# A change to a kernel

A Trainium2 kernel in raw Bass for eight cores. Each change is traced through the code before it is run; then its result is given, and at the end why.

## The inputs

From the reference program:

~~~python
D_MODEL = 1024
BATCH = 8
SEQ = 2048
DEPTH = 1
DEC_BATCH = 128
DEC_SEQ = 8
D_CONV = 512
CONV_WIDTH = 31
HG_HEADS = 4
HG_DK = 128
HG_DV = 128
D_HGRN = HG_HEADS * HG_DK
MEM_HEADS = 4
MEM_HEAD_DIM = 128
D_MEM = MEM_HEADS * MEM_HEAD_DIM
N_MEM = 256
N_BRANCH = 3
D_FF = -(-(8 * D_MODEL) // (3 * 256)) * 256
CHUNK = 32
EPS = 1e-6
D_IN = 2 * D_CONV + 4 * D_HGRN + D_MEM + N_BRANCH * D_MODEL
def setup_inputs(seed: int = 0) -> dict:
    key = jax.random.key(seed)
    ks = iter(jax.random.split(key, 32))
    def nrm(shape, scale):
        return jax.random.normal(next(ks), shape, jnp.float32) * scale
    def gain(shape):
        return 1.0 + nrm(shape, 0.02)
    return {
        'x_prompt': nrm((BATCH, SEQ, D_MODEL), 1.0),
        'x_sample': nrm((DEC_BATCH, DEC_SEQ, D_MODEL), 1.0),
        'mem_prompt': nrm((BATCH, N_MEM, D_MODEL), 1.0),
        'state_conv': nrm((DEPTH, DEC_BATCH, CONV_WIDTH - 1, D_CONV), 0.5),
        'state_hgrn': nrm((DEPTH, DEC_BATCH, HG_HEADS, HG_DK, HG_DV), 0.3),
        'cache_mem_k': nrm((DEPTH, DEC_BATCH, N_MEM, MEM_HEADS, MEM_HEAD_DIM), 1.0),
        'cache_mem_v': nrm((DEPTH, DEC_BATCH, N_MEM, MEM_HEADS, MEM_HEAD_DIM), 1.0),
        'norm_pre_mix': gain((DEPTH, D_MODEL)),
        'norm_post_mix': gain((DEPTH, D_MODEL)),
        'norm_pre_ffn': gain((DEPTH, D_MODEL)),
        'norm_post_ffn': gain((DEPTH, D_MODEL)),
        'w_in': nrm((DEPTH, D_MODEL, D_IN), D_MODEL ** -0.5),
        'conv_w': nrm((DEPTH, CONV_WIDTH, D_CONV), CONV_WIDTH ** -0.5),
        'conv_b': nrm((DEPTH, D_CONV), 0.02),
        'conv_ln_g': gain((DEPTH, D_CONV)),
        'conv_ln_b': nrm((DEPTH, D_CONV), 0.02),
        'w_conv_out': nrm((DEPTH, D_CONV, D_MODEL), D_CONV ** -0.5),
        'hg_lb_logits': nrm((DEPTH + 1, D_HGRN), 0.5),
        'hg_norm_g': gain((DEPTH, HG_DV)),
        'w_hg_out': nrm((DEPTH, D_HGRN, D_MODEL), D_HGRN ** -0.5),
        'mem_norm_g': gain((DEPTH, D_MODEL)),
        'w_mem_kv': nrm((DEPTH, D_MODEL, 2 * D_MEM), D_MODEL ** -0.5),
        'w_mem_out': nrm((DEPTH, D_MEM, D_MODEL), D_MEM ** -0.5),
        'w_out': nrm((DEPTH, D_MODEL, D_MODEL), D_MODEL ** -0.5),
        'w_ffn_gate': nrm((DEPTH, D_MODEL, D_FF), D_MODEL ** -0.5),
        'w_ffn_up': nrm((DEPTH, D_MODEL, D_FF), D_MODEL ** -0.5),
        'w_ffn_down': nrm((DEPTH, D_FF, D_MODEL), D_FF ** -0.5),
    }
~~~

## The kernel

This version passes the check below. Parts that the changes do not touch are left out, as marked.

~~~python
from contextlib import ExitStack
import numpy as np
import ml_dtypes
import concourse.bass as bass
import concourse.mybir as mybir
from concourse.bass_utils import run_bass_kernel_spmd
F32 = mybir.dt.float32
BF16 = mybir.dt.bfloat16
AF = mybir.ActivationFunctionType
ALU = mybir.AluOpType
AX = mybir.AxisListType
EPS = 1e-6
# ... lines 13 to 15 left out
O_SLICE, O_OUT, O_FGU, O_FD, N_LATE = 0, 36864, 45056, 90112, 112640
FCW = [512] * 5 + [256]
O_PIECE = [O_FGU + 8192 * i for i in range(6)]
SCALE = 128 ** -0.5
KB = 1024
# ... lines 21 to 23 left out
    def up(self, *ev):
        self.n += self.step
        self.seen[(self.name,) + ev] = self.n
        return self.sem, self.step
    def at(self, *ev):
        return self.sem, (self.known[(self.name,) + ev] if self.known else self.step)
class Group:
    def __init__(self, gi, name, kind, tiles):
        self.gi, self.name, self.kind, self.tiles = gi, name, kind, tiles
        self.W = 128 * len(tiles)
GROUPS = [Group(g, "p%d" % g, "p", list(range(4 * g, 4 * g + 4))) for g in range(4)] + [Group(4, "s", "s", [16])]
SG = GROUPS[4]
def build_program(known):
    nc = bass.Bass("TRN2", target_bir_lowering=False)
    seen = {}
    def din(name, shape, dt=F32):
        return nc.dram_tensor(name, list(shape), dt, kind="ExternalInput").ap()
    def dout(name, shape, dt=F32):
        return nc.dram_tensor(name, list(shape), dt, kind="ExternalOutput").ap()
    def dint(name, shape, dt=BF16):
        return nc.dram_tensor(name, list(shape), dt, kind="Internal").ap()
# ... lines 45 to 53 left out
    w_late = din("w_late", [128, N_LATE])
# ... lines 55 to 70 left out
    b_late = dint("b_late", [128, N_LATE])
# ... lines 72 to 78 left out
    with st:
        def sb(name, shape, dt):
            return st.enter_context(nc.sbuf_tensor(name, list(shape), dt))
        def counter(name, step=1):
            return Count(st.enter_context(nc.semaphore(name)), name, step, known, seen)
        AR = sb("arena", [128, 190 * 512], BF16)
# ... lines 85 to 106 left out
        Q = [st.enter_context(nc.psum_tensor("Q%d" % i, [128, 1024], F32)) for i in range(4)]
        def bank(b):
            return Q[b // 2][:, 512 * (b % 2):512 * (b % 2) + 512]
        def rb(off, *shape):
            n = int(np.prod(shape))
            v = AR[:, int(off) // 2:int(off) // 2 + n]
            return v if len(shape) == 1 else v.rearrange("p (a b) -> p a b", b=shape[1])
# ... lines 114 to 117 left out
        def obank(G):
            return bank(6 if G.kind == "p" else 0)
# ... lines 120 to 128 left out
        def page(base, G, h):
            return rf((108 + 8 * base) * KB + 2048 * h, 512) if G.kind == "p" else rf((108 + 2 * base) * KB + 512 * h, 128)
# ... lines 131 to 136 left out
        def HG(G, tt):
            return rf(124 * KB + 2048 * tt, 512) if G.kind == "p" else rf(112 * KB, 512)
# ... lines 139 to 142 left out
        def LF(G, n):
            return rf(71.5 * KB + 2048 * n, 512) if G.kind == "p" else Fp(G, n)
        def LK(G, n):
            return rf(79.5 * KB + 2048 * n, 512) if G.kind == "p" else Kp(G, n)
        def ln_mean(G):
            return LK(G, 1) if G.kind == "p" else Pp(G, 0)
        def ln_var(G):
            return LK(G, 2) if G.kind == "p" else Pp(G, 1)
# ... lines 151 to 164 left out
        def omT(G):
            return rb(161 * KB, 4, 512) if G.kind == "p" else rb(162 * KB, 4, 128)
# ... lines 167 to 180 left out
            return rf(180 * KB + 4 * KB * i, 1024)
        hb = rb(188 * KB, 1024)
        Vs = [rb(56 * KB, 8, 512), rb(116 * KB, 8, 512)]
        KTs = [rb((72 + 8 * i) * KB, 16, 256) for i in range(2)]
        sconvf = rf(180 * KB, 4, 480)
        S0b = [rb((96 + 2 * i) * KB, 8, 128) for i in range(2)]
        S0f = [rf((116 + 4 * i) * KB, 8, 128) for i in range(8)]
        qms = rb(174 * KB, 512)
        pns = rb(176 * KB, 1024)
        phs = rf(169 * KB, 4, 256)
        wmk, wmv, memT = rb(73 * KB, 8, 512), rb(100 * KB, 8, 512), rb(81 * KB, 8, 256)
        gMem = rf(173 * KB, 1024)
        def kvp(i):
            return rf((173, 175, 177, 85)[i] * KB, 512)
        def w2off(d):
            return (9 * d if d < 6 else 114 + 9 * (d - 6)) * KB
        def wg2(d, br, k):
            return rb(w2off(d), 24, 128)[:, 8 * br + k, :]
        def wbo(d, br, j):
            return rb(w2off(d) + 6 * KB, 12, 128)[:, 4 * br + j, :]
        wo2 = rb(132 * KB, 8, 1024)
        def hT2(G):
            return rb((56 if G.gi % 2 else 180) * KB, 8, G.W)
        def br2(G, b):
            return rb((72 + 4 * b if G.gi % 2 else (64, 68, 88)[b]) * KB, 4, G.W)
        def mT(G):
            return rb(92 * KB + 8 * KB * (G.gi % 2), 8, G.W)
        def th2(i):
            return rf(164 * KB + 2048 * i, 512)
        def acc2(i):
            return rf(172 * KB + 2048 * i, 512)
# ... lines 212 to 217 stand in the diff
            return rb(156 * KB if G.kind == "p" else 188 * KB, 8, G.W)
        fgo = [0, 16, 32, 72, 88, 104]
        def wfg(i):
            return rb(fgo[i] * KB, 8, FCW[i])
        def wfu(i):
            return rb(fgo[i] * KB + FCW[i] * 16, 8, FCW[i])
        wfd = rb(112 * KB, 22, 1024)
        def act3(j):
            return rb(156 * KB + KB * j, 512)
        def h2T(G):
            return rb(56 * KB + 8 * KB * (G.gi % 2), 8, G.W)
        def sg3(i):
            return rf((182 + 2 * i) * KB, 512)
        x3 = [rf(48 * KB, 1024), rf(52 * KB, 1024)]
        tmp3 = rf(178 * KB, 1024)
        junk3 = rb(186 * KB, 1024)
        consts_in = counter("consts_in", 16)
        vec_in = counter("vec_in", 16)
        gain_in = counter("gain_in", 16)
        wkv_in = counter("wkv_in", 16)
        w1_in = {nm: counter("w1_" + nm, 16) for nm in W1}
        bf_done = {nm: counter("bf_" + nm, 16) for nm in ("mix", "cache", "ffn")}
        x_in = [counter("x_in%d" % i, 16) for i in range(2)]
        kv_out = counter("kv_out", 16)
        hT_out = counter("hT_out", 16)
        br_out = [counter("br_out%d" % i, 16) for i in range(3)]
        conv_out = counter("conv_out", 16)
        sconv_in = counter("sconv_in", 16)
        sconv_out = counter("sconv_out", 16)
        s0f_in = [counter("s0f_in%d" % i, 16) for i in range(8)]
        s_out = [counter("s_out%d" % i, 16) for i in range(8)]
# ... lines 249 to 256 left out
        h2_out = counter("h2_out", 16)
        w3_in = [counter("w3_in%d" % i, 16) for i in range(6)]
# ... lines 259 to 262 left out
        tr_done = counter("tr_done")
        proj_done = counter("proj_done")
# ... lines 265 to 273 left out
        ss_ready = counter("ss_ready")
# ... lines 275 to 314 left out
        act_ready = counter("act_ready")
# ... lines 316 to 343 left out
        def next_tiles(G):
            return GROUPS[G.gi + 1].tiles if G.gi < 4 else []
        def tensor_program(pe):
# ... lines 347 to 356 left out
            def norm_T(n):
# ... lines 358 to 362 left out
                ins.then_inc(*tr_done.up("h", n))
# ... lines 364 to 368 left out
            ins.then_inc(*tr_done.up("vec"))
            held[0] = setup_act.at("vec")
            def memory_kv():
                pe.wait_ge(*wkv_in.at(1, 3))
                pe.wait_ge(*hT_ready.at("m1"))
                for mt in range(2):
                    for e, wv in ((0, wmk), (1, wmv)):
                        b = (4, 5, 6, 3)[2 * mt + e]
                        take(b)
                        mm(bank(b), [(memT[:, k, 128 * mt:128 * mt + 128], wv[:, k, :]) for k in range(8)]).then_inc(*proj_done.up("kv", mt, e))
                        held[b] = mem_ready.at("kv", mt, e)
                for m in range(2):
# ... lines 381 to 383 left out
                    ins.then_inc(*proj_done.up("kT", m))
                    held[4 + m] = mem_ready.at("kT", m)
            for n in GROUPS[0].tiles:
# ... lines 387 to 394 left out
            def stage_proj(G):
                hT, Wg = hTv(G), G.W
                pe.wait_ge(*hT_ready.at(G.tiles[-1]))
# ... lines 398 to 403 left out
                for tt in range(len(G.tiles)):
                    b = next_bank()
                    mm(bank(b), tok("i", tt)).then_inc(*proj_done.up(G.name, "v", tt))
# ... lines 407 to 413 left out
                for h in range(4):
                    b = next_bank()
                    mm(bank(b)[:, 0:Wg], feat("f", h)).then_inc(*proj_done.up(G.name, "f", h))
                    held[b] = act_step.at(G.name, "thf", h)
                    b = next_bank()
                    mm(bank(b)[:, 0:Wg], feat("q", h)).then_inc(*proj_done.up(G.name, "q", h))
# ... lines 420 to 423 left out
                for h in range(4):
                    b = next_bank()
                    mm(bank(b)[:, 0:Wg], feat("mq", h)).then_inc(*proj_done.up(G.name, "mq", h))
# ... lines 427 to 430 left out
                for j in range(4):
                    b = next_bank()
                    mm(bank(b)[:, 0:Wg], feat("cb", j)).then_inc(*proj_done.up(G.name, "cb", j))
                    held[b] = th_ready.at(G.name, j)
                    b = next_bank()
                    mm(bank(b)[:, 0:Wg], feat("ca", j)).then_inc(*proj_done.up(G.name, "ca", j))
                    held[b] = u_ready.at(G.name, j)
                if G.gi >= 3:
                    b = next_bank()
                    mm(bank(b), tok("cb", len(G.tiles) - 1)).then_inc(*proj_done.up(G.name, "cb", "ut"))
                    held[b] = th_ready.at(G.name, "ut")
                    b = next_bank()
                    mm(bank(b), tok("ca", len(G.tiles) - 1)).then_inc(*proj_done.up(G.name, "ca", "ut"))
# ... lines 444 to 447 left out
                for tt in range(len(G.tiles)):
                    b = next_bank()
                    mm(bank(b), tok("hgt", tt)).then_inc(*proj_done.up(G.name, "hgt", tt))
                    held[b] = hgt_ready.at(G.name, tt)
            def conv_part(G, J, bs, lo, hi):
# ... lines 453 to 458 left out
                for k in range(lo, hi):
                    for i in range(2):
                        for c in range(2):
                            j, rows, cols = 2 * J + c, slice(64 * i, 64 * i + 64), slice(64 * c, 64 * c + 64)
                            if G.kind == "p":
# ... lines 464 to 471 left out
            def ln_sums(G):
# ... lines 473 to 476 left out
                if G.kind == "p":
                    pe.wait_ge(*csq_ready.at(G.name))
                mm(bank(5)[:, 0:G.W], [(ones32[:], LK(G, j)) for j in range(3 if G.kind == "p" else 4)]).then_inc(*sums_done.up(G.name))
                held[4] = dve_step.at(G.name, "var")
                held[5] = dve_step.at(G.name, "var")
            def og_T(G, tt):
# ... lines 483 to 487 left out
                ins.then_inc(*tr_done.up("og", G.name, tt))
                held[4] = ogT_ready.at(G.name, tt)
            def stage_tiles(G):
# ... lines 491 to 500 left out
                def att_T(u):
# ... lines 502 to 506 left out
                    ins.then_inc(*tr_done.up("p", G.name, u))
# ... lines 508 to 519 left out
                for tt in range(4):
# ... lines 521 to 527 left out
                    ins.then_inc(*tr_done.up("k", G.name, tt))
# ... lines 529 to 568 left out
            def stage_sample(G):
# ... lines 570 to 577 left out
                ins.then_inc(*tr_done.up("k", "s", 0))
# ... lines 579 to 603 left out
                def mix_s(q_):
# ... lines 605 to 610 left out
                    ins.then_inc(*tr_done.up("p", "s", q_))
# ... lines 612 to 648 left out
                ins.then_inc(*tr_done.up("o", "s"))
# ... lines 650 to 653 left out
            for G in GROUPS:
                stage_proj(G)
                if G.kind == "p":
# ... lines 657 to 659 left out
            def w_out_tile(G, tt):
                ti = G.tiles[tt]
                if ti == 0:
                    pe.wait_ge(*w2_in[8].at(0))
                pe.wait_ge(*mg_ready.at(G.name, 7, 2))
                take(4)
                take(5)
                for hf in range(2):
                    ins = mm(bank(4 + hf), [(mT(G)[:, k, 128 * tt:128 * tt + 128], wo2[:, k, 512 * hf:512 * hf + 512]) for k in range(8)])
                ins.then_inc(*wo_done.up(ti))
                held[4] = dve_step.at("post", ti)
                held[5] = dve_step.at("post", ti)
            def h2_T(ti):
                pe.wait_ge(*h_ready.at(("x", ti)))
                take(6)
                pb = bank(6).bitcast(BF16)
                for k in range(8):
                    ins = pe.transpose(pb[:, 128 * k:128 * k + 128], h2b[:, 128 * k:128 * k + 128], identb[:])
                ins.then_inc(*tr_done.up("h2", ti))
                held[6] = hT_ready.at(("x", ti))
            for G in GROUPS:
                Pv = GROUPS[G.gi - 1] if G.gi else None
                pe.wait_ge(*hT2_in[G.gi % 2].at(G.gi))
                for d in range(8):
                    for br in range(3):
                        n = 3 * d + br
                        if G.gi == 0 and br == 0:
                            pe.wait_ge(*w2_in[d].at(0))
                        if n == 0:
                            pe.wait_ge(*br2_in[G.gi % 2].at(G.gi, 2))
                        take(n % 2)
                        mm(bank(n % 2)[:, 0:G.W], [(wg2(d, br, k), hT2(G)[:, k, :]) for k in range(8)]
                           ).then_inc(*proj_done.up(G.name, "g", n))
                        held[n % 2] = th_ready.at(G.name, "g", n)
                        take(2 + n % 2)
# ... lines 695 to 707 stand in the diff
                    b = 4 + 2 * (ti % 2) + hf
                    take(b)
                    for j in range(22):
                        if tt == 0 and hf == 0 and j in (0, 20):
                            pe.wait_ge(*act_ready.at(G.name, 19 if j == 0 else 21))
                        ins = pe.matmul(bank(b), lhsT=act3(j)[:, 128 * tt:128 * tt + 128], rhs=wfd[:, j, 512 * hf:512 * hf + 512], start=(j == 0), stop=(j == 21))
                    held[b] = dve_step.at("ffn", ti)
                ins.then_inc(*down_done.up(ti))
            for G in GROUPS:
                pe.wait_ge(*h2T_in[G.gi % 2].at(G.gi))
                for j in range(22):
                    i, po = divmod(128 * j, 512)
                    if G.gi == 0 and po == 0:
                        pe.wait_ge(*w3_in[i].at(1))
                    b = 2 * (j % 2)
                    take(b)
                    mm(bank(b)[:, 0:G.W], [(wfg(i)[:, k, po:po + 128], h2T(G)[:, k, :]) for k in range(8)]).then_inc(*proj_done.up(G.name, "fg", j))
                    held[b] = sg_ready.at(G.name, j)
                    take(b + 1)
                    mm(bank(b + 1)[:, 0:G.W], [(wfu(i)[:, k, po:po + 128], h2T(G)[:, k, :]) for k in range(8)]).then_inc(*proj_done.up(G.name, "fu", j))
                    held[b + 1] = act_ready.at(G.name, j)
                    if G.gi == 0 and j == 2:
                        h2_T(16)
                if G.gi == 0:
                    pe.wait_ge(*wd_in.at(10))
                for tt in range(len(G.tiles)):
                    down(G, tt)
        def scalar_program(act):
            def sum_sq(n, src, junk):
                act.activation(out=junk, in_=src, func=AF.Square, accum_out=nst(nst_of[n])[0]).then_inc(*ss_ready.up(n))
            def norm_sq(n):
                act.wait_ge(*x_in[x_slot[n]].at(n))
                if before(n) is not None:
                    act.wait_ge(*tr_done.at("h", before(n)))
                sum_sq(n, xt(x_slot[n]), hb)
            def norm_evac(n, dst):
                act.wait_ge(*tr_done.at("h", n))
                act.copy(dst, bank(3).bitcast(BF16).rearrange("p (k t) -> p k t", k=8)).then_inc(*hT_ready.up(n))
            def group_evac(G, tt):
                norm_evac(G.tiles[tt], hTv(G)[:, :, 128 * tt:128 * tt + 128])
            act.wait_ge(*tr_done.at("vec"))
# ... lines 749 to 763 left out
            def ln_silu(G, j):
                act.wait_ge(*ln_ready.at(G.name, j))
                act.activation(out=(cTp if G.kind == "p" else cTs)[:, j, :], in_=LF(G, j), func=AF.Silu, scale=vecT[:, j, 32:33], bias=vecT[:, j, 33:34]
# ... lines 767 to 771 left out
            def stage_proj(G):
                Wg = G.W
                Pv = GROUPS[G.gi - 1] if G.gi else None
                def key_windows(h):
                    if h == 3 and G.kind == "p":
# ... lines 777 to 781 left out
                    if G.kind == "p":
# ... lines 783 to 785 left out
                for tt in range(len(G.tiles)):
                    act.wait_ge(*proj_done.at(G.name, "v", tt))
# ... lines 788 to 791 left out
                for h in range(4):
                    act.wait_ge(*proj_done.at(G.name, "f", h))
# ... lines 794 to 797 left out
                    act.wait_ge(*proj_done.at(G.name, "q", h))
# ... lines 799 to 805 left out
                for h in range(4):
                    act.wait_ge(*proj_done.at(G.name, "mq", h))
# ... lines 808 to 810 left out
                for j in range(4):
                    act.wait_ge(*proj_done.at(G.name, "cb", j))
# ... lines 813 to 820 left out
                if G.gi >= 3:
                    act.wait_ge(*proj_done.at(G.name, "cb", "ut"))
                    act.wait_ge(*u_ready.at(G.name, 2))
                    if G.kind == "s":
# ... lines 825 to 827 left out
                if G.gi == 0:
                    for mt in range(2):
                        for e in range(2):
                            act.wait_ge(*proj_done.at("kv", mt, e))
                            act.copy(kvp(2 * mt + e), bank((4, 5, 6, 3)[2 * mt + e])).then_inc(*mem_ready.up("kv", mt, e))
                    for m in range(2):
                        act.wait_ge(*proj_done.at("kT", m))
                        act.copy(KTp[:, 2 * m:2 * m + 2, :].rearrange("p h m -> p (h m)"), bank(4 + m)).then_inc(*mem_ready.up("kT", m))
                key_windows(2)
                for tt in range(len(G.tiles)):
                    act.wait_ge(*proj_done.at(G.name, "hgt", tt))
                    act.wait_ge(*qd_ready.at(G.name, tt if G.kind == "p" else 3))
# ... lines 840 to 842 left out
                if G.kind == "s":
                    key_windows(3)
            def conv_out_(G, j, b):
                act.wait_ge(*conv_done.at(G.name, j // 2))
                if G.kind == "p":
# ... lines 848 to 851 left out
            def o_squares(G, tt):
                if G.kind == "p":
                    act.wait_ge(*o_done.at(G.name, tt))
                else:
                    act.wait_ge(*tr_done.at("o", "s"))
                if tt:
                    act.wait_ge(*tr_done.at("og", G.name, tt - 1))
# ... lines 859 to 861 left out
            def og_evac(G, tt):
                act.wait_ge(*tr_done.at("og", G.name, tt))
                act.copy(ogT(G)[:, :, 128 * tt:128 * tt + 128], bank(4).bitcast(BF16)[:, 0:512].rearrange("p (h t) -> p h t", h=4)).then_inc(*ogT_ready.up(G.name, tt))
            def stage_tiles(G):
# ... lines 866 to 877 left out
                def pT_evac(u):
                    act.wait_ge(*tr_done.at("p", G.name, u))
# ... lines 880 to 886 left out
                def kT_evac(tt):
                    act.wait_ge(*tr_done.at("k", G.name, tt))
# ... lines 889 to 917 left out
            def stage_sample(G):
# ... lines 919 to 943 left out
                    ins.then_inc(*exp_ready.up("s", q_))
                def pT_evac(q_):
                    act.wait_ge(*tr_done.at("p", "s", q_))
                    if q_ >= 2:
                        act.wait_ge(*mix_done.at("s", q_ - 2))
                    act.copy(pT(q_ % 2)[:, 0:256], bank(2).bitcast(BF16)[:, 0:256]).then_inc(*pT_ready.up("s", q_))
                ln_root(G)
                act.wait_ge(*tr_done.at("k", "s", 0))
                keys(0)
                state_bf(0)
                state_bf(1)
                for j in range(4):
                    ln_silu(G, j)
                act.wait_ge(*conv_out.at("all"))
                for q_ in range(4):
                    if q_ < 3:
                        keys(q_ + 1)
                        state_bf(2 * q_ + 2)
                        state_bf(2 * q_ + 3)
                    if q_ >= 1:
                        pT_evac(q_ - 1)
                    exps(q_)
                o_squares(G, 0)
                pT_evac(3)
                og_evac(G, 0)
                act.wait_ge(*mix_done.at("s", 3))
                act.copy(omT(G).rearrange("p h t -> p (h t)"), bank(3)).then_inc(*om_ready.up("s", 0))
            for G in GROUPS:
                stage_proj(G)
                if G.kind == "p":
                    stage_tiles(G)
                else:
# ... lines 976 to 985 stand in the diff
                if tt == 0 and G.gi:
                    act.wait_ge(*h2_out.at(G.gi - 1))
                act.copy(h2s(G)[:, :, 128 * tt:128 * tt + 128], bank(6).bitcast(BF16).rearrange("p (k t) -> p k t", k=8)).then_inc(*hT_ready.up(("x", ti)))
            def gate_used(G, n):
                return dve_step.at(G.name, "gp", n) if n % 3 == 0 else mg_ready.at(G.name, n // 3, n % 3)
            for G in GROUPS:
                Pv = GROUPS[G.gi - 1] if G.gi else None
                for d in range(8):
                    for br in range(3):
                        n = 3 * d + br
                        act.wait_ge(*proj_done.at(G.name, "g", n))
# ... lines 997 to 1012 stand in the diff
                if ti:
                    act.wait_ge(*ss_ready.at(("F", ti - 1)))
                sum_sq(("F", ti), Q[2 + ti % 2][:, :], junk3)
            late = None
            for G in GROUPS:
                for j in range(22):
                    if j == 1 and late is not None:
                        ffn_sq(late)
                        late = None
                    act.wait_ge(*proj_done.at(G.name, "fg", j))
                    if j >= 2:
                        act.wait_ge(*act_ready.at(G.name, j - 2))
                    elif G.gi:
                        act.wait_ge(*act_ready.at(GROUPS[G.gi - 1].name, 20 + j))
                    if G.gi == 0 and j == 1:
                        act.wait_ge(*h_ready.at(("x", 16)))
                    act.activation(out=sg3(j % 2)[:, 0:G.W], in_=bank(2 * (j % 2))[:, 0:G.W], func=AF.Silu).then_inc(*sg_ready.up(G.name, j))
                    if G.gi == 0 and j == 2:
                        h2_evac(SG, 0)
                for ti in G.tiles[:-1]:
                    ffn_sq(ti)
                late = G.tiles[-1]
            ffn_sq(late)
        def vector_program(dve):
            def own(*ev):
                return dve_step.up(*ev)
            def norm_h(n, gain):
                dve.wait_ge(*rstd_ready.at(n))
                dve.scalar_tensor_tensor(hb, xt(x_slot[n]), nst(nst_of[n])[1], gain, op0=ALU.mult, op1=ALU.mult).then_inc(*h_ready.up(n))
            dve.memset(ones32[:], 1.0).then_inc(*setup_dve.up("ones"))
            dve.memset(rb(87 * KB, 4 * 608), 0.0).then_inc(*setup_dve.up("UB"))
# ... lines 1044 to 1091 left out
            def stage_proj(G):
                Wg = G.W
                Pv = GROUPS[G.gi - 1] if G.gi else None
                turn[0] += len(G.tiles) + 12
                CH = 32 if G.kind == "p" else 8
                s0 = startp[:] if G.kind == "p" else startss
# ... lines 1098 to 1109 left out
                def gated(j):
# ... lines 1111 to 1113 left out
                    dve.wait_ge(*proj_done.at(G.name, "ca", j))
                    if G.kind == "p":
# ... lines 1116 to 1121 left out
                else:
                    dve.wait_ge(*conv_done.at(Pv.name, 1))
                    if G.kind == "p":
# ... lines 1125 to 1142 left out
                if G.gi >= 3:
# ... lines 1144 to 1146 left out
                    dve.wait_ge(*proj_done.at(G.name, "ca", "ut"))
# ... lines 1148 to 1150 left out
                turn[0] += len(G.tiles)
                if G.kind == "p":
# ... lines 1153 to 1185 left out
            def stage_tiles(G):
# ... lines 1187 to 1193 left out
                def probs(u):
# ... lines 1195 to 1198 left out
                    if u >= 2:
                        dve.wait_ge(*tr_done.at("p", G.name, u - 2))
# ... lines 1201 to 1225 left out
            def stage_sample(G):
# ... lines 1227 to 1240 left out
                def maxes(q_):
                    dve.wait_ge(*score_done.at("s", "at", q_))
                    dve.tensor_reduce(out=mx4[0:32, :], in_=Q[3][0:32, :].rearrange("p (h m) -> p h m", h=4), axis=AX.X, op=ALU.max).then_inc(*own("s", "max", q_))
                    dve.wait_ge(*dve_step.at("s", "max", q_))
                    dve.tensor_scalar(mx4[0:32, :], mx4[0:32, :], -SCALE, None, op0=ALU.mult).then_inc(*max_ready.up("s", q_))
                def probs(q_):
# ... lines 1247 to 1249 left out
                    if q_ >= 1:
                        dve.wait_ge(*tr_done.at("p", "s", q_ - 1))
                    for h in range(4):
                        ins = dve.tensor_scalar(pns[0:32, 256 * h:256 * h + 256], phs[0:32, h, :], rs4[0:32, h:h + 1], None, op0=ALU.mult)
                    ins.then_inc(*pn_ready.up("s", q_))
                for q_ in range(4):
                    masked_q(q_)
                    for c in range(4 * q_, 4 * q_ + 4):
                        sv = S0f[c // 2][:, 4 * (c % 2):4 * (c % 2) + 4, :]
                        dve.wait_ge(*sd_ready.at(c // 2))
                        dve.wait_ge(*kv_done.at("s", c))
                        dve.tensor_tensor(sv, sv, bank(c % 2).rearrange("p (h v) -> p h v", h=4), op=ALU.add).then_inc(*S_ready.up("s", c))
                    if q_ >= 1:
                        probs(q_ - 1)
                    maxes(q_)
                dve.wait_ge(*o_done.at("s", 15))
                dve.wait_ge(*conv_out.at("all"))
                dve.wait_ge(*exp_ready.at("s", 3))
                dve.tensor_copy(oTs.rearrange("p h t -> p (h t)"), bank(4)).then_inc(*own("s", "oT"))
                dve.wait_ge(*dve_step.at("s", "oT"))
                dve.tensor_tensor(oTs.rearrange("p h t -> p (h t)"), oTs.rearrange("p h t -> p (h t)"), bank(5), op=ALU.add).then_inc(*oT_ready.up("s"))
                probs(3)
                o_gate(G, 0)
            for G in GROUPS:
                stage_proj(G)
                if G.kind == "p":
                    stage_tiles(G)
                else:
                    stage_sample(G)
            def post(ti):
                dve.wait_ge(*rstd_ready.at(("w", ti)))
                dve.scalar_tensor_tensor(tmp2, Q[2][:, :], nst(nst_of[("w", ti)])[1], gPost, op0=ALU.mult, op1=ALU.mult).then_inc(*own("post", ti))
                dve.wait_ge(*dve_step.at("post", ti))
                dve.wait_ge(*x2_in[ti % 2].at(ti))
# ... lines 1284 to 1289 stand in the diff
            for G in GROUPS:
                Pv = GROUPS[G.gi - 1] if G.gi else None
                for d in range(8):
                    A = acc2(d % 2)[:, 0:G.W]
                    for br in range(3):
                        n = 3 * d + br
                        t_ = th2(n % 4)[:, 0:G.W]
                        pr = bank(2 + n % 2)[:, 0:G.W]
                        dve.wait_ge(*th_ready.at(G.name, "g", n))
                        dve.wait_ge(*proj_done.at(G.name, "p", n))
                        dve.scalar_tensor_tensor(A if br == 0 else t_, t_, 1.0, pr, op0=ALU.add, op1=ALU.mult).then_inc(*own(G.name, "gp", n))
                        if br == 1:
                            dve.wait_ge(*dve_step.at(G.name, "gp", n))
                            dve.tensor_tensor(A, A, t_, op=ALU.add).then_inc(*mg_ready.up(G.name, d, 1))
                        elif br == 2:
                            dve.wait_ge(*dve_step.at(G.name, "gp", n))
                            dve.wait_ge(*mg_ready.at(G.name, d, 1))
# ... lines 1307 to 1317 stand in the diff
                dve.wait_ge(*rstd_ready.at(("F", ti)))
                if ti:
                    dve.wait_ge(*res_ready.at(("F", ti - 1)))
                dve.scalar_tensor_tensor(tmp3, Q[2 + ti % 2][:, :], nst(nst_of[("F", ti)])[1], gA[:], op0=ALU.mult, op1=ALU.mult).then_inc(*own("ffn", ti))
                dve.wait_ge(*dve_step.at("ffn", ti))
                dve.wait_ge(*x3_in[ti % 2].at(ti))
                dve.tensor_tensor(x3[ti % 2], x3[ti % 2], tmp3, op=ALU.add).then_inc(*res_ready.up(("F", ti)))
            dve.wait_ge(*gain_in.at(3))
            late = None
            for G in GROUPS:
                for j in range(22):
                    if j == 2 and late is not None:
                        ffn_post(late)
                        late = None
                    dve.wait_ge(*sg_ready.at(G.name, j))
                    dve.wait_ge(*proj_done.at(G.name, "fu", j))
                    if j == 0 and G.gi:
                        dve.wait_ge(*down_done.at(GROUPS[G.gi - 1].tiles[-1]))
                    dve.tensor_tensor(act3(j)[:, 0:G.W], sg3(j % 2)[:, 0:G.W], bank(2 * (j % 2) + 1)[:, 0:G.W], op=ALU.mult).then_inc(*act_ready.up(G.name, j))
                for ti in G.tiles[:-1]:
                    ffn_post(ti)
                late = G.tiles[-1]
            ffn_post(late)
        def gpsimd_program(pool):
            def root(n, scale, eps):
                a, b = nst(nst_of[n])
                pool.wait_ge(*ss_ready.at(n))
                pool.tensor_scalar(a, a, scale, eps, op0=ALU.mult, op1=ALU.add).then_inc(*pool_step.up(n, "var"))
                pool.wait_ge(*pool_step.at(n, "var"))
                pool.tensor_tensor(b, a, powc[:, 0:1], op=ALU.pow).then_inc(*rstd_ready.up(n))
            late = [("mix", c) for c in range(0, O_FGU, 4096)]
            caches = [("cache", 2 * n + e) for n in range(4) for e in range(2)]
            ffn = [("ffn", c) for c in range(O_FGU, N_LATE, 4096)]
            pieces = late + caches + ffn
            def to_bf16(n):
                for _ in range(min(n, len(pieces))):
                    nm, k = pieces.pop(0)
                    if nm == "cache":
                        dst, src = (b_v[:, 8 * (k // 2):8 * (k // 2) + 8, :], cvL[:, 8 * (k // 2):8 * (k // 2) + 8, :]) if k % 2 else (
                            b_kt[:, 16 * (k // 2):16 * (k // 2) + 16, :], ckT[:, 16 * (k // 2):16 * (k // 2) + 16, :])
                    else:
                        c1 = min(k + 4096, N_LATE)
                        dst, src = b_late[:, k:c1], w_late[:, k:c1]
                    pool.dma_start(out=dst, in_=src).then_inc(*bf_done[nm].up(k))
            pool.memset(powc[:, 0:1], -0.5).then_inc(*setup_pool.up("half"))
            pool.memset(powc[:, 1:2], EPS).then_inc(*setup_pool.up("one"))
            pool.wait_ge(*consts_in.at("all"))
            pool.wait_ge(*x_in[1].at(1))
            def weights(dst, src, landed, *ev):
                for k in range(0, 8, 2):
                    pool.dma_start(out=dst[:, k:k + 2, :], in_=src[:, k:k + 2, :]).then_inc(*landed.up(*ev, k // 2))
# ... lines 1369 to 1384 left out
            def stage_proj(G):
# ... lines 1386 to 1388 left out
                if G.kind == "p":
# ... lines 1390 to 1402 left out
                for tt in range(len(G.tiles)):
# ... lines 1404 to 1425 left out
            for G in GROUPS:
                stage_proj(G)
                if G.kind == "p":
# ... lines 1429 to 1449 left out
        def sync_program(sp):
            def gain(dst, row):
                sp.dma_start(out=dst, in_=gains[row:row + 1, :].partition_broadcast(128)).then_inc(*gain_in.up(row))
# ... lines 1453 to 1456 left out
            for i, (dst, src) in enumerate(cs):
                sp.dma_start(out=dst, in_=src).then_inc(*consts_in.up("all" if i == len(cs) - 1 else i))
# ... lines 1459 to 1470 left out
            def store_hT(G):
                sp.wait_ge(*hT_ready.at(G.tiles[-1]))
# ... lines 1473 to 1476 left out
            for mt in range(2):
                for e, dst in ((0, o_mk), (1, o_mv)):
                    sp.wait_ge(*mem_ready.at("kv", mt, e))
                    sp.dma_start(out=dst[128 * mt:128 * mt + 128, :], in_=kvp(2 * mt + e)).then_inc(*kv_out.up("all" if mt and e else (mt, e)))
# ... lines 1481 to 1505 left out
            def slice_in(d):
                sp.dma_start(out=rb(w2off(d), 4608), in_=b_late[:, O_SLICE + 4608 * d:O_SLICE + 4608 * d + 4608]).then_inc(*w2_in[d].up(0))
# ... lines 1508 to 1511 left out
            sp.wait_ge(*sums_done.at("p3"))
            sp.wait_ge(*og_ready.at("p3", 3))
            for b in range(4):
                state_in(b)
            sp.wait_ge(*S_ready.at("p3", 3))
# ... lines 1517 to 1519 left out
            sp.wait_ge(*cT_ready.at("p3", 3))
# ... lines 1521 to 1526 left out
            sp.wait_ge(*bf_done["cache"].at(7))
            sp.wait_ge(*bf_done["mix"].at(O_FGU - 4096))
# ... lines 1529 to 1531 left out
            sp.wait_ge(*proj_done.at("s", "hgt", 0))
# ... lines 1533 to 1555 left out
            def load2(G):
                if G.gi >= 2:
                    sp.wait_ge(*proj_done.at(GROUPS[G.gi - 2].name, "p", 23))
                sp.wait_ge(*hT_out.at(G.gi))
                sp.dma_start(out=hT2(G), in_=hT_d[G.gi, :, :, 0:G.W]).then_inc(*hT2_in[G.gi % 2].up(G.gi))
                for b in range(3):
                    sp.wait_ge(*br_out[b].at(G.gi))
                    sp.dma_start(out=br2(G, b), in_=br_d[b, G.gi, :, :, 0:G.W]).then_inc(*br2_in[G.gi % 2].up(G.gi, b))
            sp.wait_ge(*conv_evac.at("sconv"))
            load2(GROUPS[0])
            slice_in(4)
            slice_in(5)
            sp.wait_ge(*ogT_ready.at("s", 0))
            store_br(1, SG, ogT(SG))
            sp.wait_ge(*om_ready.at("s", 0))
            store_br(2, SG, omT(SG))
            sp.wait_ge(*mix_done.at("s", 3))
            for b in range(2, 8):
                sp.wait_ge(*s_out[b].at(b))
            slice_in(6)
            slice_in(7)
            load2(GROUPS[1])
            sp.dma_start(out=wo2, in_=b_late[:, O_OUT:O_OUT + 8192].rearrange("p (k e) -> p k e", k=8)).then_inc(*w2_in[8].up(0))
            gain(gPost, 1)
            sp.wait_ge(*cT_ready.at("s", 3))
            gain(gFfn, 2)
            gain(gA[:], 3)
            def x2_load(ti):
                if ti >= 2:
                    sp.wait_ge(*x1_out[ti % 2].at(ti - 2))
                    sp.wait_ge(*h_ready.at(("x", ti - 2)))
                sp.dma_start(out=x2[ti % 2], in_=x_all[128 * ti:128 * ti + 128, :]).then_inc(*x2_in[ti % 2].up(ti))
            x2_load(0)
            x2_load(1)
            def x1_store(ti):
                sp.wait_ge(*res_ready.at(("x", ti)))
                sp.dma_start(out=x1_d[128 * ti:128 * ti + 128, :], in_=x2[ti % 2]).then_inc(*x1_out[ti % 2].up(ti))
            def h2_store(G):
                sp.wait_ge(*hT_ready.at(("x", G.tiles[-1])))
                sp.dma_start(out=h2_d[G.gi, :, :, 0:G.W], in_=h2s(G)).then_inc(*h2_out.up(G.gi))
            def load3(G):
                if G.gi >= 2:
# ... lines 1598 to 1629 stand in the diff
            w3_load(4)
            w3_load(5)
            sp.wait_ge(*tr_done.at("h2", 16))
            sp.wait_ge(*x1_out[0].at(16))
            for i in range(11):
                sp.dma_start(out=wfd[:, 2 * i:2 * i + 2, :], in_=b_late[:, O_FD + 2048 * i:O_FD + 2048 * i + 2048].rearrange("p (k e) -> p k e", k=2)).then_inc(*wd_in.up(i))
            h2_store(SG)
            sp.wait_ge(*h2_out.at(4))
            load3(GROUPS[1])
            x3_load(0)
            x3_load(1)
            for G in GROUPS:
                for ti in G.tiles:
                    sp.wait_ge(*res_ready.at(("F", ti)))
                    sp.dma_start(out=y[128 * ti:128 * ti + 128, :], in_=x3[ti % 2]).then_inc(*y_out[ti % 2].up(ti))
                    if ti + 2 < 17:
                        x3_load(ti + 2)
                    if ti == G.tiles[0] and G.gi and G.gi + 1 < 5:
                        load3(GROUPS[G.gi + 1])
            sp.wait_ge(*kv_out.at("all"))
            sp.wait_ge(*conv_out.at("all"))
            sp.wait_ge(*sp_out.at(0))
            sp.wait_ge(*sconv_out.at(0))
            for i in range(2):
                sp.wait_ge(*y_out[i].at(16 - i))
        with nc.Block() as block:
            block.tensor(tensor_program)
            block.scalar(scalar_program)
            block.vector(vector_program)
            block.gpsimd(gpsimd_program)
            block.sync(sync_program)
    return nc, seen
# ... lines 1662 to 1674 left out
def make_in_maps(inp):
# ... lines 1676 to 1688 left out
    for i in range(6):
        c0 = 512 * i
        late += [rows(wg[:, c0:c0 + FCW[i]]), rows(wu[:, c0:c0 + FCW[i]])]
# ... lines 1692 to 1736 left out
    return tuple(np.ascontiguousarray(a, np.float32) for a in (yp, ys, ncp, nhp, mk, mv, ncs, nhs))
~~~

## The check

Each version is built for the chip and then run in the instruction-level simulator with its race detector on. The run must end, and the outputs must be finite and agree with the reference within bounds. A version can fail by a data race, a semaphore race, a deadlock, NaN or inf, wrong values, a read of memory that it has not written, or a refusal by the build. The simulator fills memory that was never written with NaN and refuses most reads of bytes that still belong to an earlier tile.

## Change 1, to the kernel above

~~~diff
--- before.py
+++ after.py
@@ -212,6 +212,7 @@
         x2 = [rf(148 * KB, 1024), rf(152 * KB, 1024)]
         tmp2 = rf(176 * KB, 1024)
         h2b = rb(112 * KB, 1024)
+        junk2 = rb(54 * KB, 1024)
         gPost = rf(84 * KB, 1024)
         gFfn = rf(108 * KB, 1024)
         def h2s(G):
@@ -695,13 +696,16 @@
                         mm(bank(2 + n % 2)[:, 0:G.W], [(wbo(d, br, j), br2(G, br)[:, j, :]) for j in range(4)]
                            ).then_inc(*proj_done.up(G.name, "p", n))
                         held[2 + n % 2] = dve_step.at(G.name, "gp", n)
+                    if G.gi >= 2 and d == 0:
+                        h2_T(GROUPS[G.gi - 2].tiles[3])
+                    if Pv and G.kind == "p" and d % 2 == 0 and d >= 2:
+                        h2_T(Pv.tiles[d // 2 - 1])
+                    if G.kind == "s" and d % 2 and d >= 3:
+                        h2_T(Pv.tiles[d // 2 - 1])
                     if Pv and d % 2 == 0:
-                        if d >= 2:
-                            h2_T(Pv.tiles[d // 2 - 1])
                         w_out_tile(Pv, d // 2)
-                if Pv:
-                    h2_T(Pv.tiles[3])
             w_out_tile(SG, 0)
+            h2_T(GROUPS[3].tiles[3])
             def down(G, tt):
                 ti = G.tiles[tt]
                 for hf in range(2):
@@ -976,10 +980,13 @@
                     stage_sample(G)
             def post_sq(ti):
                 act.wait_ge(*wo_done.at(ti))
-                sum_sq(("w", ti), Q[2][:, :], h2b)
+                if ti:
+                    act.wait_ge(*ss_ready.at(("x", ti - 1)))
+                sum_sq(("w", ti), Q[2][:, :], junk2)
             def x1_sq(ti):
                 act.wait_ge(*res_ready.at(("x", ti)))
-                sum_sq(("x", ti), x2[ti % 2], h2b)
+                act.wait_ge(*ss_ready.at(("w", ti)))
+                sum_sq(("x", ti), x2[ti % 2], junk2)
             def h2_evac(G, tt):
                 ti = G.tiles[tt]
                 act.wait_ge(*tr_done.at("h2", ti))
@@ -997,16 +1004,25 @@
                         if n >= 4 or Pv:
                             act.wait_ge(*gate_used(G if n >= 4 else Pv, (n + 20) % 24))
                         act.activation(out=th2(n % 4)[:, 0:G.W], in_=bank(n % 2)[:, 0:G.W], func=AF.Tanh, scale=0.5).then_inc(*th_ready.up(G.name, "g", n))
-                    if Pv:
+                    if G.gi >= 2 and d == 0:
+                        h2_evac(GROUPS[G.gi - 2], 3)
+                    if G.kind == "s":
+                        if d % 2 == 0:
+                            if d >= 2:
+                                x1_sq(Pv.tiles[d // 2 - 1])
+                            post_sq(Pv.tiles[d // 2])
+                        elif d >= 3:
+                            h2_evac(Pv, d // 2 - 1)
+                    elif Pv:
                         if d % 2 == 0:
                             if d >= 2:
                                 h2_evac(Pv, d // 2 - 1)
                             post_sq(Pv.tiles[d // 2])
                         else:
                             x1_sq(Pv.tiles[d // 2])
-                if Pv:
-                    h2_evac(Pv, 3)
+            x1_sq(GROUPS[3].tiles[3])
             post_sq(16)
+            h2_evac(GROUPS[3], 3)
             x1_sq(16)
             def ffn_sq(ti):
                 act.wait_ge(*down_done.at(ti))
@@ -1284,6 +1300,8 @@
                 dve.tensor_tensor(x2[ti % 2], x2[ti % 2], tmp2, op=ALU.add).then_inc(*res_ready.up(("x", ti)))
             def pre_ffn(ti):
                 dve.wait_ge(*rstd_ready.at(("x", ti)))
+                if ti:
+                    dve.wait_ge(*tr_done.at("h2", ti - 1))
                 dve.scalar_tensor_tensor(h2b, x2[ti % 2], nst(nst_of[("x", ti)])[1], gFfn, op0=ALU.mult, op1=ALU.mult).then_inc(*h_ready.up(("x", ti)))
             dve.wait_ge(*gain_in.at(1))
             dve.wait_ge(*gain_in.at(2))
@@ -1307,11 +1325,17 @@
                             if d == 0 and G.gi >= 2:
                                 dve.wait_ge(*wo_done.at(GROUPS[G.gi - 2].tiles[-1]))
                             dve.tensor_tensor(mT(G)[:, d, :], A, t_, op=ALU.add).then_inc(*mg_ready.up(G.name, d, 2))
-                    if Pv:
+                    if G.kind == "s":
+                        if d % 2:
+                            post(Pv.tiles[d // 2])
+                        elif d >= 2:
+                            pre_ffn(Pv.tiles[d // 2 - 1])
+                    elif Pv:
                         if d % 2 == 0:
                             post(Pv.tiles[d // 2])
                         else:
                             pre_ffn(Pv.tiles[d // 2])
+            pre_ffn(GROUPS[3].tiles[3])
             post(16)
             pre_ffn(16)
             def ffn_post(ti):
@@ -1598,32 +1622,34 @@
                     sp.wait_ge(*proj_done.at(GROUPS[G.gi - 2].name, "fu", 21))
                 sp.wait_ge(*h2_out.at(G.gi))
                 sp.dma_start(out=h2T(G), in_=h2_d[G.gi, :, :, 0:G.W]).then_inc(*h2T_in[G.gi % 2].up(G.gi))
-            for G in GROUPS[1:]:
-                Pv = GROUPS[G.gi - 1]
-                if G.kind == "s":
-                    sp.wait_ge(*proj_done.at("p3", "p", 23))
-                    load3(GROUPS[0])
-                for ti in Pv.tiles:
-                    x1_store(ti)
-                    if ti + 2 < 17:
-                        x2_load(ti + 2)
-                    if ti == Pv.tiles[0] and G.gi < 4:
-                        load2(GROUPS[G.gi + 1])
-                h2_store(Pv)
-            sp.wait_ge(*proj_done.at("s", "p", 23))
-            sp.wait_ge(*bf_done["ffn"].at(N_LATE - 2048))
+            def w3_load(i):
+                n = 8 * FCW[i]
+                for e, dst in ((0, wfg(i)), (1, wfu(i))):
+                    sp.dma_start(out=dst, in_=b_late[:, O_PIECE[i] + n * e:O_PIECE[i] + n * e + n].rearrange("p (k e) -> p k e", k=8)).then_inc(*w3_in[i].up(e))
             def x3_load(ti):
                 if ti >= 2:
                     sp.wait_ge(*y_out[ti % 2].at(ti - 2))
                 sp.wait_ge(*x1_out[ti % 2].at(ti))
                 sp.dma_start(out=x3[ti % 2], in_=x1_d[128 * ti:128 * ti + 128, :]).then_inc(*x3_in[ti % 2].up(ti))
-            def w3_load(i):
-                n = 8 * FCW[i]
-                for e, dst in ((0, wfg(i)), (1, wfu(i))):
-                    sp.dma_start(out=dst, in_=b_late[:, O_PIECE[i] + n * e:O_PIECE[i] + n * e + n].rearrange("p (k e) -> p k e", k=8)).then_inc(*w3_in[i].up(e))
-            w3_load(0)
-            w3_load(1)
-            w3_load(2)
+            for G in GROUPS[1:]:
+                Pv = GROUPS[G.gi - 1]
+                for ti in Pv.tiles:
+                    x1_store(ti)
+                    if ti + 2 < 17:
+                        x2_load(ti + 2)
+                    if ti == Pv.tiles[0]:
+                        if G.gi >= 2:
+                            h2_store(GROUPS[G.gi - 2])
+                        if G.gi < 4:
+                            load2(GROUPS[G.gi + 1])
+                        else:
+                            load3(GROUPS[0])
+                            sp.wait_ge(*bf_done["ffn"].at(N_LATE - 2048))
+                    elif G.kind == "s":
+                        i = ti - Pv.tiles[1]
+                        sp.wait_ge(*proj_done.at("s", "p", (5, 11, 17)[i]))
+                        w3_load(i)
+            h2_store(GROUPS[3])
             x1_store(16)
             w3_load(3)
             sp.wait_ge(*h_ready.at(("x", 16)))
~~~

### Trace

1. Hunks, in order.
 - `junk2 = rb(54 * KB, 1024)`: new bf16 scratch, 2 KiB, at 54 to 56 KiB.
 - Tensor: `h2_T` of each prompt group's last tile moves into d == 0 two groups later. In the sample group the others move to d = 3, 5, 7, and tile 15 comes after `w_out_tile(SG, 0)`. PSUM banks 4, 5 and 6.
 - Scalar: `post_sq` and `x1_sq` write `junk2` with waits on `ss_ready`. `h2_evac` and the sample group's `x1_sq` are rescheduled.
 - Vector: `pre_ffn` gains `tr_done.at("h2", ti - 1)`. The sample group runs `post` at odd d and `pre_ffn` at even d, with `pre_ffn(15)` after the loop.
 - Sync: `h2_store` of group g moves into the loop of group g + 2. `load3(GROUPS[0])` loses its `proj_done` wait. `w3_load(0..2)` move into the sample group's loop, and `h2_store(GROUPS[3])` comes after it.

2. Is 54 to 56 KiB free? `w2off(5)` is 45 KiB and a slice is 9 KiB, so slice 5 ends at 54. `hT2` of odd groups starts at 56. `x3[1]` is 52 to 56, but `x3_load(1)` is issued after `sp.wait_ge(*h_ready.at(("x", 16)))`, and that event follows `x1_sq(16)`, the last writer of `junk2`. Earlier users of these bytes are in left-out lines; the first write waits `wo_done(0)`, which follows all earlier PE work. Successive writes are chained w0, x0, w1, x1 by the added waits. The junk buffer closes on the printed lines.

3. Is `h2b` still protected? ACT no longer writes it. DVE writes tile ti after `tr_done.at("h2", ti - 1)`, and PE reads after `h_ready`. For ti = 4: `pre_ffn(4)` at group 1's successor (G = 2), d = 1, needs `h2_T(3)`, which PE issues at G = 2, d = 0, and that needs `pre_ffn(3)` from G = 1, d = 7. This is ordered and acyclic.

4. Deadlock in a middle trip, G = 2? `h2_evac(p1, 0)` at d = 2 waits `h2_out.at(0)`. Sync reaches `h2_store(GROUPS[0])` after `x1_store(4)` and `x2_load(6)`, and the latter waits `h_ready(("x", 4))`, produced by DVE at d = 1 from ACT's `x1_sq(4)` at d = 1. Nothing there needs ACT at d = 2. `hT_ready(("x", 3))` was raised by ACT at d = 0. No cycle.

5. Deadlock in the sample group? `w_out_tile(12)` at d = 0, `post_sq(12)` at d = 0, `post(12)` at d = 1, `x1_sq(12)` and `pre_ffn(12)` at d = 2, `h2_T(12)` and its evacuation at d = 3. The evacuation waits `h2_out.at(2)`, and sync stores group 2 after `x2_load(14)`, which needs only `pre_ffn(12)`. `w_out_tile(13)` at d = 2 takes banks 4 and 5 held by `post(12)`. The last trip: `post(15)` at d = 7 needs `x2_load(15)`, issued after `pre_ffn(13)` at d = 4.
 Then PE does `w_out_tile(SG, 0)` and `h2_T(15)`; ACT does `x1_sq(15)`, `post_sq(16)`, `h2_evac(15)`, `x1_sq(16)`; DVE does `pre_ffn(15)`, `post(16)`, `pre_ffn(16)`. Each needs only earlier items. The GpSimd order of roots, and where the last bf16 pieces are issued against the moved `bf_done["ffn"]` wait, lie in left-out lines; the ACT order w, x, w, x is unchanged.

6. Does removing `proj_done.at("p3", "p", 23)` expose `hT2` of p3 (56 to 64 KiB) to `load3(GROUPS[0])`? That load now follows `x1_store(12)`, which waits `res_ready(("x", 12))`. The chain runs back through `post(12)`, `rstd_ready` and `post_sq(12)` to `wo_done(12)`, which PE raises after every p3 projection. The Trainium skill's TensorE page says matmuls complete in program order, so the region is free.

7. Do the early `w3_load`s overwrite live slices? Piece 0 is 0 to 16 KiB (slices 0, 1) after "p" 5, the end of d = 1. Piece 1 is 16 to 32 (slices 1 to 3) after "p" 11, the end of d = 3. Piece 2 is 32 to 48 (slices 3 to 5) after "p" 17, the end of d = 5. All three constants are right, since the group's gate matmuls precede those events on PE.

8. What about the bytes of `h2s`? For a prompt group `h2s` is `rb(156 * KB, 8, 512)`: 8 KiB, 156 to 164. `act3(j)` is `rb(156 * KB + KB * j, 512)`, so `act3(0)` to `act3(7)` lie exactly on it. Which wait separates `h2_store(GROUPS[3])`, a DMA reading 156 to 164, from DVE's first writes of `act3`?
 - Before: `h2_store(p3)` stood in the queue ahead of `w3_load(0)`, and PE's first FFN matmul waits `w3_in[0].at(1)`, so the FFN could start only after a later DMA of the same queue had landed.
 - After: `w3_load(0)`, `w3_load(1)` and `w3_load(2)` are all issued before `h2_store(GROUPS[3])`. That path has gone.

9. Following DVE to `act3(0)`: it waits `sg_ready.at("p0", 0)`, `proj_done.at("p0", "fu", 0)`, and earlier `gain_in` and the `pre_ffn(16)` waits. `proj_done` needs `h2T_in[0].at(0)` and `w3_in[0].at(1)`, both loaded in the sample loop. `sg_ready` 0 needs ACT past `h2_evac(GROUPS[3], 3)` and `x1_sq(16)`; these order the ACT write of `h2s` but not the DMA read. The `down_done` wait is for `G.gi` nonzero only.
 The sole consumer of `h2_out.at(3)` is `h2_evac(SG, 0)`, run by ACT at j == 2 after `sg_ready` for j = 2 has been raised. So `act3(0)`, `act3(1)` and `act3(2)` can be written without it; only from j = 3 does ACT's order bring it in.

10. Could timing or another semaphore cover it? `h2_store(GROUPS[3])` starts once `hT_ready(("x", 15))` is raised. In parallel ACT runs `x1_sq(16)`, GpSimd a root, DVE `pre_ffn(16)` and then `act3(0)`. The store moves 1 MiB, which the Trainium skill's DMA page puts at about 6 µs even for a load alone, with fixed completion latency. DVE waits no semaphore raised by this store or by `x1_store(16)` behind it. The DMA's read of k = 0, 1, 2 of `h2s` and DVE's writes of the same bytes are unordered on every schedule.

11. Remaining places. `w3_load(3)` to 72 to 88 follows `x1_store(16)`, hence `post(16)` and its read of `gPost`. `w3_load(5)` over `gFfn` follows `h_ready(("x", 16))`. `wfd` over `h2b` follows `tr_done.at("h2", 16)`. The `h2s` rewrites for groups 1, 2 and 3 all wait `h2_out` of the group before. New operands are SBUF bf16 outputs of ACT, which are legal.

12. Weighing: the schedule appears to run to its end, and the one fault found is the lost ordering between `h2_store(GROUPS[3])` reading 156 to 164 KiB and `act3(0..2)` overwriting 156 to 159. It depends on no chance path, so the race detector should report it; wrong values for p3 would be only its consequence. The forecast is a data race.

Verdict before the run: it fails with a data race (chance of passing: 7 in 100).

### Result

The version failed with a data race.

~~~text
RaceCondition: Single-core race (core 0)
WRITE(arena) without proper synchronization with prior op READ(arena) that updates h2_out to 64, but this WRITE only waited on h2_out >= 48. The prior op is SDMA packets on HWDGE queue of SP (qSPDynamicHW) engines 0,1,2,3,4,5,6,7,8,9,10,11,12,13,14,15 (#172 on engine 0).
Prior Instruction I-14851 :  SP DMACopy out=[dt.bfloat16@h2_d_set+1572864:[[4096, 128], [1, 4096]]] in=[dt.bfloat16@arena_set+79872:[[97280, 128], [1, 4096]]] queue=qSPDynamicHW mode=Copy oob_is_err=True cce_op=AluOpType.bypass single_packet=False ant_dge_precooked=True  update:S[h2_out]+=16
Current Instruction I-13479 : DVE TensorTensor out=[dt.bfloat16@arena_set+79872:[[97280, 128], [1, 512]]] in=[dt.float32@arena_set+46592:[[48640, 128], [1, 512]], dt.float32@Q0_set+512:[[1024, 128], [1, 512]]] op=AluOpType.mult  update:S[act_ready]++1
~~~

## Trying a fix

Steps 8 to 10 found this fault. Element 79872 at two bytes is 156 KiB: the prior SP copy reads 4096 elements there and raises `h2_out` to 64, while the DVE multiply writes 512, `act3(0)`, knowing only 48. DVE needs a wait for `h2_out.at(3)`.

~~~diff
--- before.py
+++ after.py
@@ -1348,4 +1348,5 @@
                 dve.tensor_tensor(x3[ti % 2], x3[ti % 2], tmp3, op=ALU.add).then_inc(*res_ready.up(("F", ti)))
             dve.wait_ge(*gain_in.at(3))
+            dve.wait_ge(*h2_out.at(3))
             late = None
             for G in GROUPS:
~~~

The wait puts every `act3` write after the fourth store has landed. The store needs only `h2_evac(GROUPS[3], 3)` and loads that precede it, none behind this DVE point, so no cycle arises. The fifth increment, to 80, follows ACT's own wait for 64 through `hT_ready(("x", 16))`, so the count is safe. The remaining risk is a later race in the moved loads that this one hid; the printed regions show none. Chance of passing: 90 in 100.

The patched version passed the check.

The run confirms that the patch cures the race in the simulator; the patched version was not run on a chip. It keeps the whole change and gives up only the overlap of p3's store with the first gate products, which the shared bytes forbid. The forecast's "needs only `h2_evac(GROUPS[3], 3)` and loads that precede it" is false: SP must also pass `x1_store(15)`, which waits for `res_ready`. The printed lines show no second place to mend.

## Why change 1 failed

Deciding rule, from the message and the code: a write over a DMA's source must be ordered after that DMA's read.

Before the change queue order gave this. By the Trainium skill's DMA page, on one queue of one engine a later descriptor's completion means that earlier ones have finished reading, and p3's store and `w3_load(0)` both span 128 partitions, hence 16 engines.

A chip has the same gap and could store gate products as p3's `h2_d` data; not run.

The trace in hindsight. The forecast was right, and steps 8 to 10 decided it.

Step 9 is false in "The sole consumer of `h2_out.at(3)` is `h2_evac(SG, 0)`": `load3(GROUPS[3])` also runs `sp.wait_ge(*h2_out.at(G.gi))`. It is issued only during group 2's result stores, so it cannot protect `act3(0)` to `act3(2)`, and the finding stands.

Step 5 says that `x2_load(14)` "needs only `pre_ffn(12)`"; it also waits `x1_out[0].at(12)`, which closes no cycle.

Step 2 (earlier users of 54 to 56 KiB) and step 5 (GpSimd order, last bf16 pieces) rested on left-out lines. The patched version keeps both arrangements and passes, which settles them for the simulator only. No second fault showed.

To carry over. When a DMA store is moved later in its queue, past loads whose semaphores gate the next phase, check which wait still orders the store's read before the first write that reuses its source bytes, down to the first iterations before any other engine waits for the store.
